# A change to a kernel

A Trainium2 kernel in raw Bass. Each change is traced through the code before it is run; then its result is given, and at the end why.

## The inputs

From the reference program:

~~~python
D_MODEL = 1024
BATCH = 1
SEQ = 256
DEPTH = 1
DEC_BATCH = 8
DEC_SEQ = 1
PAST_LEN = 2048
PAGE_SIZE = 128
A_HEADS = 8
HEAD_DIM = 64
A_WIDTH = A_HEADS * HEAD_DIM
PATTERNS = ((128, 1), (512, 4), (2048, 16))
MAX_WINDOW = 2048
BLOCK = 128
NUM_BUCKETS = 32
MAX_DISTANCE = 2048
SCALE = HEAD_DIM ** -0.5
NEG = -1e30
R_HEADS = 8
R_HEAD = 64
R_WIDTH = R_HEADS * R_HEAD
DECAY_LORA = 64
AAA_LORA = 64
GATE_LORA = 128
GN_EPS = 64e-5
N_RWKV_COLS = 3 * R_WIDTH + DECAY_LORA + AAA_LORA + GATE_LORA
N_IN_COLS = 3 * A_WIDTH + N_RWKV_COLS + 2 * D_MODEL
N_EXPERTS = 32
TOP_K = 4
D_EXPERT = D_MODEL
SWIGLU_LIMIT = 7.0
SWIGLU_ALPHA = 1.702
MOE_BLOCK = 128
RMS_EPS = 1e-6
kernel_name = 'dilated_rwkv7_moe_hybrid_step'
_drawn_inputs = setup_inputs
def setup_inputs(seed: int = 0) -> dict:
    key = jax.random.key(seed)
    ks = iter(jax.random.split(key, 40))
    nrm = lambda shape, scale: jax.random.normal(next(ks), shape, jnp.float32) * scale
    wbuf = min(MAX_WINDOW, PAST_LEN)
    L = DEPTH
    return {
        'x_prompt': nrm((BATCH, SEQ, D_MODEL), 1.0),
        'x_sample': nrm((DEC_BATCH, DEC_SEQ, D_MODEL), 1.0),
        'cache_k': nrm((L, DEC_BATCH, wbuf, A_HEADS, HEAD_DIM), 1.0),
        'cache_v': nrm((L, DEC_BATCH, wbuf, A_HEADS, HEAD_DIM), 1.0),
        'state_wkv': nrm((L, DEC_BATCH, R_HEADS, R_HEAD, R_HEAD), 0.3),
        'state_shift': nrm((L, DEC_BATCH, N_RWKV_COLS), 1.0),
        'rel_bias': nrm((NUM_BUCKETS, A_HEADS), 0.3),
        'ln1': 1.0 + nrm((L, D_MODEL), 0.01),
        'w_in': nrm((L, D_MODEL, N_IN_COLS), D_MODEL ** -0.5),
        'rwkv_mu': jax.random.uniform(next(ks), (L, N_RWKV_COLS), jnp.float32),
        'w0': jax.random.uniform(next(ks), (L, R_WIDTH), jnp.float32, -4.0, 1.0),
        'w_decay_up': nrm((L, DECAY_LORA, R_WIDTH), 0.5 * DECAY_LORA ** -0.5),
        'a0': nrm((L, R_WIDTH), 0.1),
        'w_a_up': nrm((L, AAA_LORA, R_WIDTH), AAA_LORA ** -0.5),
        'w_g_up': nrm((L, GATE_LORA, R_WIDTH), GATE_LORA ** -0.5),
        'k_k': 0.85 + nrm((L, R_WIDTH), 0.05),
        'k_a': 1.0 + nrm((L, R_WIDTH), 0.05),
        'r_k': nrm((L, R_HEADS, R_HEAD), 0.1),
        'gn_w': 1.0 + nrm((L, R_WIDTH), 0.01),
        'gn_b': nrm((L, R_WIDTH), 0.01),
        'w_branch_a': nrm((L, A_WIDTH, D_MODEL), A_WIDTH ** -0.5),
        'w_branch_b': nrm((L, R_WIDTH, D_MODEL), R_WIDTH ** -0.5),
        'w_out': nrm((L, D_MODEL, D_MODEL), D_MODEL ** -0.5),
        'ln2': 1.0 + nrm((L, D_MODEL), 0.01),
        'w_router': nrm((L, D_MODEL, N_EXPERTS), D_MODEL ** -0.5),
        'b_router': nrm((L, N_EXPERTS), 0.01),
        'w_gate_up': nrm((L, N_EXPERTS, D_MODEL, 2 * D_EXPERT), D_MODEL ** -0.5),
        'b_gate_up': nrm((L, N_EXPERTS, 2 * D_EXPERT), 0.01),
        'w_down': nrm((L, N_EXPERTS, D_EXPERT, D_MODEL), D_EXPERT ** -0.5),
        'b_down': nrm((L, N_EXPERTS, D_MODEL), 0.01),
        'ln_f': 1.0 + nrm((D_MODEL,), 0.01),
    }
def setup_inputs(seed=0):
    import zlib
    import numpy as np
    out = dict(_drawn_inputs(seed))
    spreads = {}
    factors = {'ln1': 2.77,
     'gn_w': 21.521,
     'gn_b': 36.812,
     'b_gate_up': 23.156,
     'b_down': 64.0,
     'ln_f': 166.049,
     'ln2': 4.089,
     'b_router': 4.273}
    for name, (base, spread) in spreads.items():
        noise = np.random.default_rng([zlib.crc32(name.encode()), seed]).standard_normal(out[name].shape)
        drawn = base * np.exp(spread * noise) if base else spread * noise
        out[name] = __import__('jax').numpy.asarray(drawn.astype(out[name].dtype))
    for name, factor in factors.items():
        out[name] = (out[name] * factor).astype(out[name].dtype)
    return out
~~~

## The kernel

This version passes the check below. Parts that the changes do not touch are left out, as marked.

~~~python
import concourse.bass as bass
from concourse import mybir
from contextlib import ExitStack
import numpy as np
F32 = mybir.dt.float32
I32 = mybir.dt.int32
ALU = mybir.AluOpType
ACT = mybir.ActivationFunctionType
AX = mybir.AxisListType
D = 1024
S = 256
NB = 8
T = S + NB
ROWS = [128, 128, NB]
NM = len(ROWS)
KD = D // 128
H = 8
# ... lines 18 to 22 left out
CH = 32
NCH = S // CH
NE = 32
FE = 1024
SLOT = 64
# ... lines 28 to 40 left out
def shape_constants():
# ... lines 42 to 63 left out
    for dist, rows in ((dist_p, H), (dist_s, NB * H)):
# ... lines 65 to 67 left out
        out += [hot, np.ascontiguousarray(np.broadcast_to(log, (rows, len(dist))))]
    return {"c_mats": mats, "c_hot_p": out[0], "c_log_p": out[1], "c_hot_s": out[2], "c_log_s": out[3],
            "c_own": (np.arange(128)[:, None] % 32 == np.arange(512)[None, :] // 64).astype(np.float32)}
def psum_jobs():
    jobs = ["par", "ssT"] + [f"hT{m}{g}" for m in range(NM) for g in range(2)]
# ... lines 73 to 75 left out
    jobs += [f"nk{c}" for c in range(4)] + ["qn"] + [f"kn{m}" for m in range(NM)] + pr(5)
    jobs += pr(6) + [f"vn{m}" for m in range(NM)] + ["s0", "s1"]
# ... lines 78 to 90 left out
    jobs += [f"mb{d}" for d in range(KD)]
# ... lines 92 to 97 left out
GROUPS = [2, 3, 4, 0, 1, 5, 6]
GC = 6
def build(nc, A, O):
    jobs = psum_jobs()
    assert len(set(jobs)) == len(jobs)
    bank = {j: n % 8 for n, j in enumerate(jobs)}
    turn = {j: n // 8 + 1 for n, j in enumerate(jobs)}
    BG, BU, BY, BX = [bank[j] for j in ("rk", "ro1", "ht11", "ht10")]
    BA = ((bank["ro2"], bank["ro0"]), (bank["ht01"], bank["wo11"]))
    with ExitStack() as ctx:
        def sb(name, n, dt=F32, parts=128):
            return ctx.enter_context(nc.sbuf_tensor(name, [parts, n], dt))
# ... lines 110 to 116 stand in the diff
            v = base[:, off:off + n]
            if len(dims) > 1:
                names = "abcd"[:len(dims)]
                v = v.rearrange("p (" + " ".join(names) + ") -> p " + " ".join(names),
                                **{k: d for k, d in zip(names[1:], dims[1:])})
            return v
        def bc(ap, at, n):
            ap = ap.unsqueeze(at)
            shape = list(ap.shape)
            shape[at] = n
            return ap.broadcast_to(shape)
# ... lines 128 to 160 left out
        hT = view(WORK, 17576, KD, T)
# ... lines 162 to 179 left out
        mixT = view(WORK, 17576, KD, T)
        WIN = [view(RING, 6144 * i, KD, GC * 128) for i in range(2)]
        vn = view(RING, 0, NM, 512)
        ssb = view(RING, 1536, 2, 384)
        ptb = view(RING, 2304, 2, 384)
        qB = view(RING, 6144, NB, 512)
        own = view(RING, 11776, 512)
        Kb = [view(RING, 18432 + 1536 * i, 3, 512) for i in range(2)]
        kn = view(RING, 21504, NM, 512)
        PROD = [view(RING, 10240, 3, 512), view(RING, 23040, 3, 512)]
        Vb = [view(RING, 3072, 3, 512), view(RING, 4608, 3, 512), Kb[0], view(RING, 6144, 3, 512),
              view(RING, 7680, 3, 512), Kb[1], PROD[0], PROD[1]]
        B3 = view(RING, 12288, H, 384)
        scanY = view(RING, 15360, 4 * NCH, 2 * CH)
        pts = view(RING, 15360, 3, NB, 32)
        pvm = view(RING, 15360 + 768, 2, 512)
        biasS = view(RING, 17408, NKEY)
        s64 = view(RING, 17729, NKEY)
        scs = view(RING, 18050, 3, 64)
        qn = view(RING, 17729, 512)
        X = view(RING, 18432, NM, D)
        XS = view(RING, 18432 + 3072, NM, D)
# ... lines 202 to 208 left out
        arr = [view(RING, 2048 * i, 4, 4, 128) for i in range(10)]
        natV = view(RING, 20480, 2, 512)
        natK = view(RING, 20480 + 1024, 2, 512)
        natC = view(RING, 20480 + 2048, 2, 512)
        natB = view(RING, 20480 + 3072, 2, 512)
        aA, aAT, aL1T, aL2T, aBrk, aBrb, aAuk, aA2, aA2T, aI = arr
        HG = aA2
        AV = view(RING, 2048 * 2, 4, 4, 64)
        TT = view(RING, 0, NCH, 4, 128)
        Zc = view(RING, 2048 * 2, NCH, 4, 64)
        STd = view(RING, 2048 * 3, 4, 4, 128)
        STe = view(RING, 2048 * 9, 4, 4, 128)
        stc = [view(RING, 2048 * 6 + 256 * i, 4, 64) for i in range(NCH)]
        wkvn = view(WORK, 10184, 4, 128)
        wa = view(RING, 2048 * 4, 4, D)
        wb = view(WORK, 20744, 4, D)
        wo = view(RING, 0, KD, D)
# ... lines 226 to 233 stand in the diff
        accs = view(WORK, 7144, 512)
        lnfb = view(WORK, 8168, D)
        wr = view(WORK, 9192, KD, NE)
# ... lines 237 to 243 stand in the diff
                t = view(WORK, where[0], *dims)
                where[0] += int(np.prod(dims))
                assert where[0] <= end
                return t
            return place
        place = places(9480, 10184)
        rexp = place(NM, NE)
        sel = place(2, 2, SLOT)
        selgT = place(256)
        pick = place(SLOT)
        gsT = place(NB)
        sqh = place(2, 2)
        sqs = place(1)
        rss = place(1)
        ngm = place(NM)
        gsum = place(NM)
        place = places(19688, 20448)
        posx = place(2, PASSES * NE + 2)
        gate = place(NM, NE)
        selr = place(NM, NE)
# ... lines 264 to 270 stand in the diff
        XG = [place(2, 4, 2, SLOT), view(WORK, 17576, 2, 4, 2, SLOT)]
        actT = place(4, 128)
        yS = place(512)
        selg = place(2, 128)
        npass = sb("npass", 1, I32)
        full = [sem(f"bank{b}_full") for b in range(8)]
        evac = [sem(f"bank{b}_evacuated") for b in range(8)]
        SEM = {}
        def S_(name):
            if name not in SEM:
                SEM[name] = sem(name)
            return SEM[name]
# ... lines 283 to 287 left out
        def psum(job, *dims, parts=128):
            return view(PS[bank[job]], 0, *dims)[:parts]
# ... lines 290 to 309 left out
        def _(sp):
            def load(dst, src, name):
                sp.dma_start(dst, src).then_inc(S_(name), 16)
            def wait_pe(job):
                sp.wait_ge(full[bank[job]], turn[job])
            for m in range(2):
                load(X[:, m, :], A["x_prompt"][0, m * 128:(m + 1) * 128, :], f"ld_x{m}")
            load(X[:NB, 2, :], A["x_sample"][:, 0, :], "ld_x2")
            load(C["ident"], A["c_mats"][:, 0:128], "ld_ident")
            def load_win(i, part=""):
                c0, n = {"": (0, 768), "a": (0, 384), "b": (384, 384)}[part]
                src = A["w_in"][0, :, GROUPS[i] * 768 + c0:GROUPS[i] * 768 + c0 + n].rearrange("(k p) n -> p k n", p=128)
                load(WIN[i % 2][:, :, c0:c0 + n], src, f"ld_win0{part}" if part else f"ld_win_{i % 2}")
            load_win(0, "a")
            row = lambda name, n: A[name].rearrange("l (c p) -> (l c) p", p=128)
            for name, at, n in (("ln1", P_LN1, 8), ("rwkv_mu", P_MU, CR), ("w0", P_W0, 4), ("a0", P_A0, 4),
                                ("k_k", P_KK, 4), ("k_a", P_KA, 4), ("gn_w", P_GW, 4), ("gn_b", P_GB, 4)):
                load(par[at:at + n, :], row(name, n), "ld_par")
            load(par[P_RK:P_RK + 4, :], A["r_k"][0].rearrange("(c a) d -> c (a d)", a=2), "ld_par")
            load(ss[:NB, :], A["state_shift"][0], "ld_ss")
            load_win(0, "b")
            load(WORK[:, 128:128 * len(CONST_NAMES)], A["c_mats"][:, 128:], "ld_mats")
            load_win(1)
            load(wlora[0:64, 0, :], A["w_decay_up"][0], "ld_lora")
            load(wlora[64:128, 0, :], A["w_a_up"][0], "ld_lora")
            load(wlora[:, 1, :], A["w_g_up"][0], "ld_lora")
            load(relb[:32, :], A["rel_bias"], "ld_bias")
            load(hot_p[:32], A["c_hot_p"], "ld_bias")
            load(log_p[:H], A["c_log_p"], "ld_bias")
            load(hot_s[:32], A["c_hot_s"], "ld_bias")
            load(log_s[:64], A["c_log_s"], "ld_bias")
# ... lines 341 to 344 left out
            def load_cached(dst, src, b, name):
                for t, n, first, step in cuts:
                    rows = src[0, b, first:first + step * (n - 1) + 1:step].rearrange("s h d -> s (h d)")
                    load(dst[:n, t, :], rows, name)
            def load_new(dst, new, b, name):
                load(dst[96:97, 2, :], new[b:b + 1, 2, :], name)
            def load_v(v):
                load_cached(Vb[v], A["cache_v"], v, f"ld_v{v // 4}")
                load_new(Vb[v], vn, v, f"ld_v{v // 4}")
            sp.wait_ge(S_("kv_zero"), 1)
            for b in range(2):
                load_cached(Kb[b], A["cache_k"], b, f"ld_k{b}")
            after(sp, "kn2")
            for b in range(2):
                load_new(Kb[b], kn, b, f"ld_k{b}")
            for m in range(2):
                sp.dma_start(O["pk"][0, 0, m * 128:(m + 1) * 128].rearrange("s h d -> s (h d)"), kn[:, m, :]).then_inc(S_("st_out"), 16)
            sp.dma_start(O["sk"][0, :, 0].rearrange("b h d -> b (h d)"), kn[:NB, 2, :]).then_inc(S_("st_out"), 16)
            for b in range(2, NB):
                sp.wait_ge(S_("pool_prod"), b - 1)
                load_cached(Kb[b % 2], A["cache_k"], b, f"ld_k{b % 2}")
                load_new(Kb[b % 2], kn, b, f"ld_k{b % 2}")
            after(sp, "vn2")
            load_v(0)
            load_v(1)
            for m in range(2):
                sp.dma_start(O["pv"][0, 0, m * 128:(m + 1) * 128].rearrange("s h d -> s (h d)"), vn[:, m, :]).then_inc(S_("st_out"), 16)
            sp.dma_start(O["sv"][0, :, 0].rearrange("b h d -> b (h d)"), vn[:NB, 2, :]).then_inc(S_("st_out"), 16)
            sp.wait_ge(S_("pool_prod"), NB - 1)
            load_v(2)
            sp.wait_ge(S_("pool_prod"), NB)
            for v in (3, 4, 5):
                load_v(v)
            for v in (6, 7):
                sp.wait_ge(S_("s_red"), v + 1)
                load_v(v)
            wait_pe("s7")
            sp.wait_ge(S_("st_sv"), 32)
            for vh in range(2):
                for b in range(NB):
                    p0 = vh * 64 + b * H
                    load(svec[p0:p0 + H], sv_d[b].rearrange("x (h d) -> h x d", h=H), "ld_svec")
            after(sp, "Rp11")
            load(wa, A["w_branch_a"][0].rearrange("(k p) n -> p k n", p=128), "ld_wa")
            load(wb, A["w_branch_b"][0].rearrange("(k p) n -> p k n", p=128), "ld_wb")
            after(sp, "yt7")
            load(wo, A["w_out"][0].rearrange("(k p) n -> p k n", p=128), "ld_wo")
            sp.wait_ge(S_("ld_ysn"), 16)
            for m in range(2):
                load(acc[:, m, :], A["x_prompt"][0, m * 128:(m + 1) * 128, :], "ld_acc")
# ... lines 395 to 401 stand in the diff
                load(ebias[i * NE:(i + 1) * NE, :], A["b_gate_up"][0, :, i * FE:(i + 1) * FE], "ld_ebias")
            sp.wait_ge(S_("moe_zero"), 1)
            for g in range(2):
                load(yS[g * 64:g * 64 + NE, :], A["b_down"][0, :, g * 512:(g + 1) * 512], "ld_bdown")
            wgu = A["w_gate_up"][0]
# ... lines 407 to 420 stand in the diff
            sp.wait_ge(S_("npass"), 1)
            passes = sp.value_load(npass[0:1, 0:1], min_val=1, max_val=PASSES)
            with sp.If(passes > 1):
                with sp.Fori(1, passes) as p:
                    with sp.Fori(0, NE // 4) as q:
                        first = sp.snap(q * 4)
                        load_experts(first, sp.snap(p * NE + first))
            for m in range(2):
                for g in range(2):
                    sp.wait_ge(S_("y"), 2 * m + g + 1)
                    sp.dma_start(O["yp"][0, m * 128:(m + 1) * 128, g * 512:(g + 1) * 512], acc[:, m, g * 512:(g + 1) * 512]).then_inc(S_("st_y"), 16)
            sp.wait_ge(S_("st_y"), 16 * 4)
        @block.scalar
        def _(act):
            A_ = Chain(act, "act_step")
            def evacuate(job, dst, src, func=ACT.Copy, **kw):
                take(act, job)
                A_.free(nc.scalar.activation(dst, src, func, **kw), job)
            act.wait_ge(S_("eps"), 1)
            for m in range(NM):
                n = ROWS[m]
# ... lines 442 to 444 left out
            for m in range(NM):
                n = ROWS[m]
                A_.ready(nc.scalar.activation(rs1[:n, m:m + 1], sq1[:n, m:m + 1], ACT.Sqrt, bias=eps[:n], scale=1.0 / D), "rms1", m + 1)
# ... lines 448 to 463 left out
            for c in range(4):
# ... lines 465 to 468 left out
                dst = scanX[:, c * NCH:(c + 1) * NCH, CH:2 * CH]
                A_.free(nc.scalar.activation(dst, psum(job, T)[:, 0:S].rearrange("p (a b) -> p a b", b=CH),
# ... lines 471 to 491 left out
            for m in range(NM):
                evacuate(f"kn{m}", kn[:ROWS[m], m, :], psum(f"kn{m}", 512, parts=ROWS[m]))
# ... lines 494 to 497 left out
            act.dma_start(own, A["c_own"]).then_inc(S_("ld_own"), 16)
            project(6)
            for m in range(NM):
                evacuate(f"vn{m}", vn[:ROWS[m], m, :], psum(f"vn{m}", 512, parts=ROWS[m]))
# ... lines 502 to 534 left out
            for k, dst in (("A2T", aA2T), ("LX", aAT), ("LX2", aA2), ("AV", None), ("HG", None)):
                for g, (m, pr) in enumerate(GRP):
# ... lines 537 to 541 left out
                    else:
                        evacuate(job, dst[:, g], psum(job, 4, 128))
# ... lines 544 to 571 left out
            def rms2(i):
                m = MORDER[i]
                n = ROWS[m]
                after(act, "wo2" if m == 2 else f"wo{m}1")
                A_(nc.scalar.activation(h2[:n, m, :], acc[:n, m, :], ACT.Square, accum_out=sq1[:n, m:m + 1]))
                A_.ready(nc.scalar.activation(rs1[:n, m:m + 1], sq1[:n, m:m + 1], ACT.Sqrt, bias=eps[:n], scale=1.0 / D), "rms2", i + 1)
            def h2_T(m):
                for g in range(2):
                    evacuate(f"ht{m}{g}", h2T[:, 4 * g:4 * g + 4, m * 128:m * 128 + ROWS[m]], psum(f"ht{m}{g}", 4, ROWS[m]))
# ... lines 581 to 583 left out
            act.wait_ge(S_("h2"), 1)
# ... lines 585 to 591 left out
            for i, m in enumerate(MORDER):
                n = ROWS[m]
                act.wait_ge(S_("sel_r"), i + 1)
                A_.ready(nc.scalar.activation(rexp[:n, m, :], lgt[:n, m, 0:NE], ACT.Exp, bias=ngm[:n, m:m + 1]), "r_exp", i + 1)
            act.wait_ge(S_("gate_s_full"), 1)
            for g in range(2):
                nc.scalar.activation(gsT[g * 64:g * 64 + NE], PS[BX][0:NE, 0:NB], ACT.Copy).then_inc(S_("gate_s_out"), 1)
            def gathered(P, half, count):
                act.wait_ge(S_("xg_full"), count)
                nc.scalar.activation(XG[P % 2][:, half, :, :, OWN:SLOT],
                                     PS[BX][:, :].rearrange("p (c e s) -> p c e s", c=4, e=2)[:, :, :, OWN:SLOT], ACT.Copy)\
# ... lines 603 to 611 left out
            A_(nc.scalar.activation(selgT[0:NE], PS[BY][0:NE, 0:256], ACT.Copy))
            nc.scalar.activation(selgT[64:64 + NE], PS[BY][0:NE, 0:256], ACT.Copy).then_inc(S_("selgT_out"), 1)
            act.wait_ge(S_("npass"), 1)
            nc.scalar.activation(lss[:1], lss[:1], ACT.Copy).then_inc(S_("y_out"), 1)
            passes = act.value_load(npass[0:1, 0:1], min_val=1, max_val=PASSES)
            with act.Fori(0, passes) as p:
                with act.Fori(0, NE // 4) as q:
                    for j in range(4):
                        it = act.snap(p * NE + q * 4 + j)
                        act.wait_ge(S_("gt"), it + 1)
                        nc.scalar.activation(sg, gt, ACT.Sigmoid, scale=ALPHA).then_inc(S_("sg"), 1)
                        gathered(j // 2 + 1, j % 2, it + 3)
                        act.wait_ge(S_("actT_full"), it + 1)
                        nc.scalar.activation(actT, PS[BG][:, :].rearrange("p (c s) -> p c s", c=4), ACT.Copy).then_inc(S_("actT_out"), 1)
# ... lines 626 to 632 stand in the diff
                act.wait_ge(S_("cmb_full"), m + 1)
                for g in range(2):
                    A_.ready(nc.scalar.activation(h2[:, m, g * 512:(g + 1) * 512], PS[BA[m][g]][:, :], ACT.Square, accum_out=sqh[:, m, g:g + 1]),
                             "sq_half", 2 * m + g + 1)
                act.wait_ge(S_("sq_sum"), m + 1)
                A_.ready(nc.scalar.activation(rs1[:, m:m + 1], sq1[:, m:m + 1], ACT.Sqrt, bias=eps, scale=1.0 / D), "rms3", m + 1)
                if m == 0:
                    act.wait_ge(S_("samp_ms"), 1)
                    A_.ready(nc.scalar.activation(rss, PS[BX][:, 0:1], ACT.Sqrt, bias=eps, scale=1.0 / D), "samp_rms", 1)
            for g in range(2):
                act.wait_ge(S_("y_samp"), g + 1)
# ... lines 644 to 646 left out
        def _(pool):
# ... lines 648 to 656 left out
            pool.dma_start(B3[:, :, 128:384], bass.AP(bvec_d.tensor, 127, [[NREL - 1, 128], [128 * NREL, H], [1, 256]])).then_inc(S_("ld_B3"), 16)
            pool.dma_start(B3[:, :, 0:128], bass.AP(bvec_d.tensor, 255, [[NREL - 1, 128], [128 * NREL, H], [1, 128]])).then_inc(S_("ld_B3"), 16)
# ... lines 659 to 666 left out
            sw = A["state_wkv"][0].rearrange("b h v k -> (b h) v k")
# ... lines 668 to 707 left out
        def _(dve):
# ... lines 709 to 716 left out
            for m in range(NM):
                n = ROWS[m]
# ... lines 719 to 722 left out
            for m in range(NM):
                n = ROWS[m]
# ... lines 725 to 729 left out
            V(v.memset(RING[96:128, 18432:21504], 0.0))
# ... lines 731 to 750 left out
            src, dst = scanX, scanY
            for i, reach in enumerate((1, 2, 4, 8, 16)):
                ins = tt(dst[:, :, CH:2 * CH], src[:, :, CH:2 * CH], src[:, :, CH - reach:2 * CH - reach], ALU.add)
                V.ready(ins, "scan_done", 1) if i == 4 else V(ins)
                src, dst = dst, src
# ... lines 756 to 799 left out
            def reduce_b(b):
                dve.wait_ge(S_("pool_prod"), b + 1)
                src = PROD[b % 2].rearrange("p t (h d) -> p t h d", h=H)
                V.ready(v.tensor_reduce(scs[:, :, b * H:(b + 1) * H], src, AX.X, ALU.add),
# ... lines 804 to 846 left out
            for m in range(2):
                for k, dst in (("tC", natC), ("tB", natB)):
                    take(dve, f"{k}{m}")
                    V.free(v.tensor_copy(dst[:, m, :], psum(f"{k}{m}", 512)), f"{k}{m}")
            dve.wait_ge(S_("st_out"), 16 * 6)
            def masked(kind, *pairs):
                for g, (m, pr) in enumerate(GRP):
                    job = f"{kind}{m}{pr}"
                    take(dve, job)
                    for n, (dst, mask) in enumerate(pairs):
                        ins = tt(dst[:, g], psum(job, 4, 128), bc(C[mask], 1, 4), ALU.mult)
# ... lines 858 to 908 left out
            def transfer(c):
# ... lines 910 to 915 left out
                else:
                    V.ready(v.tensor_copy(stc[0], Zc[:, 0]), "state", 1)
                    dve.sem_inc(evac[bank[job]], 1)
            def merge(k, n, d):
                take(dve, f"{k}{d}")
                w = sgT[:, n * KD + d, :]
# ... lines 922 to 951 left out
            for d in range(KD):
                merge("mb", 1, d)
                V.ready(tt(mixT[:, d, :], sgT[:, d, :], sgT[:, KD + d, :], ALU.add), "mix", d + 1)
            for t, value in ((lgt, BIG), (posx, 0.0), (yS, 0.0), (thr, 1.0), (gsamp, 0.0), (accs, 0.0)):
                V(v.memset(t, value))
            V.ready(v.memset(selgT, 0.0), "moe_zero", 1)
            def residual(m):
                n = ROWS[m]
                a = lambda g: acc[:n, m, g * 512:(g + 1) * 512]
                if m == 2:
                    take(dve, "wo2")
                    for j in range(4):
                        ins = tt(a(j % 2), PS[bank["wo2"]][32 * j:32 * j + n, :], a(j % 2), ALU.add)
# ... lines 965 to 969 left out
            def norm2(i):
                m = MORDER[i]
                n = ROWS[m]
                dve.wait_ge(S_("rms2"), i + 1)
                V(v.reciprocal(rs1[:n, m:m + 1], rs1[:n, m:m + 1]))
                V.ready(v.scalar_tensor_tensor(h2[:n, m, :], acc[:n, m, :], rs1[:n, m:m + 1], ln2b[:n], ALU.mult, ALU.mult),
                        "h2", i + 1)
            def route(i):
                m = MORDER[i]
                n = ROWS[m]
                take(dve, f"ro{m}")
                V.free(tt(lgt[:n, m, 0:NE], psum(f"ro{m}", NE, parts=n), brow_r[:n], ALU.add), f"ro{m}")
                V(v.max(max8[:n, m, :], lgt[:n, m, :]))
                V(v.match_replace(rep[:n, m, :], max8[:n, m, :], lgt[:n, m, :], NEG))
                V(v.tensor_scalar(ngm[:n, m:m + 1], max8[:n, m, 4:5], -1.0, None, ALU.mult))
# ... lines 985 to 992 left out
            def gates(i):
                m = MORDER[i]
                n = ROWS[m]
# ... lines 996 to 1000 left out
            dve.wait_ge(S_("ld_router"), 32)
# ... lines 1002 to 1008 left out
            for q in (0, 64):
                V(v.tensor_copy(gsamp[q:q + NB, 0:NE], PS[BX][q:q + NB, 64:64 + NE]))
# ... lines 1011 to 1023 left out
            V.ready(v.tensor_scalar(pick[0:2 * NE], C["ones"][0:2 * NE, 0:SLOT], chosen[0:2 * NE, 0:1], None, ALU.mult), "pick", 1)
            dve.wait_ge(S_("samp_bias"), 1)
            dve.wait_ge(S_("samp_x"), 2)
            V(tt(accs[0:NB], PS[BY][0:NB, :], accs[0:NB], ALU.add))
            V.ready(tt(accs[64:64 + NB], PS[BY][64:64 + NB, :], accs[64:64 + NB], ALU.add), "samp_out", 1)
            gates(1)
            gates(2)
            for b in range(1, PASSES):
                V(v.tensor_scalar(posx[:, :, b * NE:(b + 1) * NE], posx[:, :, 0:NE], float(-FREE * b), None, ALU.add))
            passes = dve.value_load(npass[0:1, 0:1], min_val=1, max_val=PASSES)
            with dve.Fori(0, passes) as p:
                with dve.Fori(0, NE // 2) as pair:
# ... lines 1036 to 1042 stand in the diff
                            for n in range(4):
                                v.tensor_scalar(sel[:, n // 2, n % 2, :], C["slots"][:, 0:SLOT], posx[:, n // 2, bass.ds(it + 2 + n % 2, 1)], None,
                                                ALU.is_equal).then_inc(S_("sel_next"), 1)
                        dve.wait_ge(S_("gt"), it + 1)
                        dve.wait_ge(S_("up"), it + 1)
                        v.scalar_tensor_tensor(up, up, 1.0, gt, ALU.add, ALU.mult).then_inc(S_("upgt"), 1)
                        dve.wait_ge(S_("upgt"), it + 1)
                        dve.wait_ge(S_("sg"), it + 1)
                        tt(up, up, sg, ALU.mult).then_inc(S_("act"), 1)
                        for m in range(2):
                            v.tensor_scalar(selg[:, m, :], C["slots"], posx[:, m, bass.ds(it, 1)],
                                            gate[:, m, bass.ds(ex, 1)], ALU.is_equal, ALU.mult).then_inc(S_("selg"), 1)
                        v.tensor_scalar(pick[0:2 * NE], C["ones"][0:2 * NE, 0:SLOT], chosen[0:2 * NE, bass.ds(ex + 1, 1)], None,
                                        ALU.mult).then_inc(S_("pick"), 1)
                        dve.wait_ge(S_("y_out"), it + 2)
                        dve.wait_ge(S_("samp_out"), it + 1)
                        v.scalar_tensor_tensor(accs, yS, gsamp[:, bass.ds(it, 1)], accs, ALU.mult, ALU.add).then_inc(S_("samp_out"), 1)
# ... lines 1060 to 1066 left out
            def norm3(m, g):
                a = acc[:, m, g * 512:(g + 1) * 512]
                v.scalar_tensor_tensor(a, PS[BA[m][g]][:, :], rs1[:, m:m + 1], lnfb[:, g * 512:(g + 1) * 512], ALU.mult, ALU.mult)\
# ... lines 1070 to 1084 left out
        def _(pe):
# ... lines 1086 to 1091 left out
            def transposes(job, pieces, width, parts=128):
                give(job)
                for n, src in enumerate(pieces):
                    rows = src.shape[0]
                    last = nc.tensor.transpose(PS[bank[job]][:parts, n * width:n * width + rows], src, C["ident"][:rows, :rows])
                done(last, job)
# ... lines 1098 to 1102 left out
            for m in range(NM):
                pe.wait_ge(S_("xs"), m + 1)
                for g in range(2):
                    transposes(f"hT{m}{g}", [XS[:ROWS[m], m, (4 * g + c) * 128:(4 * g + c + 1) * 128] for c in range(4)], ROWS[m])
            after(pe, "hT20", "hT21")
            def project(*groups):
                for g in groups:
                    gi = GROUPS.index(g)
                    for j in range(GC):
# ... lines 1112 to 1117 left out
                        for k in range(KD):
                            last = mm(psum(job, T), WIN[gi % 2][:, k, j * 128:(j + 1) * 128], hT[:, k, :], start=k == 0, stop=k == KD - 1)
# ... lines 1120 to 1132 left out
            for k, lo, hi, w, src in (("lw", 0, 64, 0, 12), ("la", 64, 128, 0, 12), ("lg", 0, 128, 1, 13)):
                for c in range(4):
                    give(f"{k}{c}")
                    done(mm(psum(f"{k}{c}", T), wlora[lo:hi, w, c * 128:(c + 1) * 128], xr[lo:hi, src, :], start=True, stop=True), f"{k}{c}")
# ... lines 1137 to 1141 left out
            def natural(name, at):
                for m in range(NM):
                    transposes(f"{name}{m}", [qkvT[:, at + c, m * 128:m * 128 + ROWS[m]] for c in range(4)], 128, ROWS[m])
# ... lines 1145 to 1168 left out
            for h in range(H):
# ... lines 1170 to 1190 left out
                if h == 3:
                    pe.wait_ge(S_("s_red"), NB)
                    give("sst")
                    for t in range(3):
                        last = nc.tensor.transpose(PS[bank["sst"]][:64, KO[t]:KO[t] + KT[t]], scs[:KT[t], t, :], C["ident"][:KT[t], :KT[t]])
                    done(last, "sst")
                if h == 6:
                    pe.wait_ge(S_("s_pn"), 1)
                    give("spt")
                    for t in range(3):
                        last = nc.tensor.transpose(PS[bank["spt"]][:KT[t], t * 64:t * 64 + 64], s64[:64, KO[t]:KO[t] + KT[t]], C["ident"][:64, :64])
# ... lines 1202 to 1228 left out
            def pairs(lhs, rhs):
                def fn(out, g, m, pr, hh):
                    q = slice(pr * 64, pr * 64 + 64)
                    tok = slice(m * 128, m * 128 + 128)
                    return mm(out, lhs[q, hh, tok], rhs[q, hh, tok], start=True, stop=True)
                return fn
            def prod(lhs, rhs):
                return lambda out, g, m, pr, hh: mm(out, lhs[:, g, hh, :], rhs[:, g, hh, :], start=True, stop=True)
# ... lines 1237 to 1261 left out
            def hg(out, g, m, pr, hh):
                a, b = AV[:, g, hh, :], natK[:, m, head(pr, hh)]
                both = bass.AP(a.tensor, a.offset, [list(a.ap[0]), [b.offset - a.offset, 2], [1, 64]])
# ... lines 1265 to 1294 left out
            def branch(k, d, w, src):
                give(f"{k}{d}")
                for c in range(4):
                    last = mm(psum(f"{k}{d}", T), w[:, c, d * 128:(d + 1) * 128], src[:, c, :], start=c == 0, stop=c == 3)
# ... lines 1299 to 1317 left out
            for c in range(1, NCH):
                job = f"yt{c}"
                pe.wait_ge(S_("std"), c)
                give(job)
                d = STd[:, c - 1] if c - 1 < 4 else STe[:, c - 5]
                for hh in range(4):
                    last = mm(psum(job, 4, CH)[:, hh, :], d[:, hh, :], Rp[:, hh, c * CH:(c + 1) * CH], start=True, stop=True)
                done(last, job)
            after(pe, f"st{NCH - 1}")
            transposes("wkv", [stc[NCH - 1][:, hh, :] for hh in range(4)], 128, 64)
# ... lines 1328 to 1334 stand in the diff
            for c in range(4):
                pe.wait_ge(S_("y_sq"), c + 1)
                give(f"va{c}")
                done(mm(psum(f"va{c}", T), C["head_mean"], e4w[:, c, :], start=True, stop=True), f"va{c}")
            pe.wait_ge(S_("ld_wb"), 16)
            for c in range(4):
                pe.wait_ge(S_("obT"), c + 1)
                for d in range(KD):
                    if c == 0:
                        give(f"mb{d}")
                    last = mm(psum(f"mb{d}", T), wb[:, c, d * 128:(d + 1) * 128], YT[:, c, :], start=c == 0, stop=c == 3)
                    if c == 3:
                        done(last, f"mb{d}")
            pe.wait_ge(S_("ld_wo"), 16)
            def out_projection(m, g):
                job = f"wo{m}{g}"
                give(job)
                for k in range(KD):
# ... lines 1353 to 1365 stand in the diff
                give(f"ro{m}")
                for k in range(KD):
                    last = mm(psum(f"ro{m}", NE, parts=n), h2T[:, k, m * 128:m * 128 + n], wr[:, k, :], start=k == 0, stop=k == KD - 1)
                done(last, f"ro{m}")
            give("wo2")
            for k in range(4):
                pe.wait_ge(S_("mix"), 2 * k + 2)
                for j in range(4):
                    kk, g = 2 * k + j // 2, j % 2
                    last = mm(PS[bank["wo2"]][32 * j:32 * j + NB, :], mixT[:, kk, S:T], wo[:, kk, g * 512:(g + 1) * 512],
# ... lines 1376 to 1382 stand in the diff
            out_projection(1, 0)
            h2_T(1)
            out_projection(1, 1)
            pe.wait_ge(S_("ld_router"), 32)
# ... lines 1387 to 1393 stand in the diff
                bank_free(BA[m][g])
                mm(PS[BA[m][g]][:, :], C["ident"], acc[:, m, g * 512:(g + 1) * 512], start=True, stop=False)
            open_sum(1, 0)
            open_sum(1, 1)
            h2_T(2)
            logits(1)
            open_sum(0, 0)
            pe.wait_ge(S_("gate"), 1)
            bank_free(BX)
            nc.tensor.transpose(PS[BX][0:NE, 0:NB], gate[:NB, 2, :], C["ident"][:NB, :NB])
            for g in range(2):
                last = mm(PS[BX][g * 64:g * 64 + 64, 64:64 + NE], C["idstack"][0:NB, 0:64], gate[:NB, 2, :], start=True, stop=True)
# ... lines 1406 to 1413 left out
            mm(rk[:, 1, :], C["before"], selr[:, 1, :], start=False, stop=False)
            done(mm(rk[:, 2, :], C["ones"], selr[:, 1, :], start=False, stop=True), "rk")
            open_sum(0, 1)
            pe.wait_ge(S_("gate_s_out"), 2)
            pe.wait_ge(S_("ld_bdown"), 32)
            bank_free(BY)
            for g in range(2):
                q = slice(g * 64, g * 64 + NE)
                last = mm(PS[BY][g * 64:g * 64 + NB, :], gsT[q], yS[q, :], start=True, stop=True)
            last.then_inc(S_("samp_bias"), 1)
# ... lines 1424 to 1437 stand in the diff
            bank_free(BG)
            pe.wait_ge(S_("ld_ebias"), 32)
            bias(1)
            pe.wait_ge(S_("xgT_out"), 1)
            gather(1)
            pe.wait_ge(S_("gate"), 3)
            pe.wait_ge(S_("samp_out"), 1)
            for m in range(2):
                last = nc.tensor.transpose(PS[BY][0:NE, m * 128:(m + 1) * 128], gate[:, m, :], C["ident"])
            last.then_inc(S_("gateT_full"), 1)
            def combine(it):
                pe.wait_ge(S_("selgT_out"), it + 1)
                pe.wait_ge(S_("y_out"), it + 1)
                for m in range(2):
                    for g in range(2):
                        q = slice(g * 64, g * 64 + 64)
                        mm(PS[BA[m][g]][:, :], selgT[q, m * 128:(m + 1) * 128], yS[q, :], start=False, stop=False)
            pe.wait_ge(S_("npass"), 1)
            passes = pe.value_load(npass[0:1, 0:1], min_val=1, max_val=PASSES)
            def expert(j, it, turn4):
                pe.wait_ge(S_("xgT_out"), it + 1)
# ... lines 1459 to 1474 stand in the diff
                    pe.wait_ge(S_("sel_next"), it * 2 + 4)
                pe.wait_ge(S_("xgT_out"), it + 2)
                gather(j % 2)
                pe.wait_ge(S_("act"), it + 1)
                for c in range(4):
                    last = nc.tensor.transpose(PS[BG][:, c * 128:(c + 1) * 128], up[:, c:512:4], C["ident"])
                last.then_inc(S_("actT_full"), 1)
                pe.wait_ge(S_("selg"), it * 2 + 2)
                for m in range(2):
                    last = nc.tensor.transpose(PS[BY][:, m * 128:(m + 1) * 128], selg[:, m, :], C["ident"])
# ... lines 1485 to 1501 stand in the diff
                    turn4 = pe.snap(p * (NE // 4) + q)
                    for j in range(4):
                        expert(j, pe.snap(turn4 * 4 + j), turn4)
            end = pe.snap(passes * NE)
            pe.wait_ge(S_("selgT_out"), end + 1)
            pe.wait_ge(S_("y_out"), end + 1)
            for m in range(2):
                for g in range(2):
                    q = slice(g * 64, g * 64 + 64)
                    last = mm(PS[BA[m][g]][:, :], selgT[q, m * 128:(m + 1) * 128], yS[q, :], start=False, stop=True)
                last.then_inc(S_("cmb_full"), 1)
            pe.wait_ge(S_("samp_sq"), 1)
            for g in range(2):
                last = mm(PS[BX][g * 64:g * 64 + 64, 0:1], C["idstack"][:, 0:64], sqs, start=True, stop=True)
            last.then_inc(S_("samp_ms"), 1)
_INS = ["x_prompt", "x_sample", "cache_k", "cache_v", "state_wkv", "state_shift", "rel_bias", "ln1", "w_in", "rwkv_mu",
        "w0", "w_decay_up", "a0", "w_a_up", "w_g_up", "k_k", "k_a", "r_k", "gn_w", "gn_b", "w_branch_a", "w_branch_b",
        "w_out", "ln2", "w_router", "b_router", "w_gate_up", "b_gate_up", "w_down", "b_down", "ln_f"]
_OUTS = [("yp", (1, S, D)), ("ys", (NB, 1, D)), ("pk", (1, 1, S, H, E64)), ("pv", (1, 1, S, H, E64)),
         ("pwkv", (1, 1, H, E64, E64)), ("pshift", (1, 1, RC)), ("sk", (1, NB, 1, H, E64)), ("sv", (1, NB, 1, H, E64)),
         ("swkv", (1, NB, H, E64, E64)), ("sshift", (1, NB, RC))]
def kernel(**inputs):
# ... lines 1524 to 1528 left out
    A = {n[3:]: nc.dram_tensor(n, a.shape, mybir.dt.from_np(a.dtype), kind="ExternalInput").ap() for n, a in arrays.items()}
    O = {n: nc.dram_tensor(f"out_{n}", shape, F32, kind="ExternalOutput").ap() for n, shape in _OUTS}
    build(nc, A, O)
    r = run_bass_kernel_spmd(nc, [arrays], core_ids=[0])
    return tuple(r.results[0][f"out_{n}"] for n, _ in _OUTS)
~~~

## The check

Each version is built for the chip and then run in the instruction-level simulator with its race detector on. The run must end, and the outputs must be finite and agree with the reference within bounds. A version can fail by a data race, a semaphore race, a deadlock, NaN or inf, wrong values, a read of memory that it has not written, or a refusal by the build. The simulator fills memory that was never written with NaN and refuses most reads of bytes that still belong to an earlier tile.

## Change 1, to the kernel above

~~~diff
--- before.py
+++ after.py
@@ -110,7 +110,7 @@
         def sem(name):
             return ctx.enter_context(nc.semaphore(name))
         RING = sb("ring", 24576)
-        WORK = sb("work", 28600)
+        WORK = sb("work", 28648)
         PS = [ctx.enter_context(nc.psum_tensor(f"ps{b}", [128, 512], F32)) for b in range(8)]
         def view(base, off, *dims):
             n = int(np.prod(dims))
@@ -226,8 +226,7 @@
         YT = view(WORK, 20744 + 6176, 4, T)
         e4w = view(WORK, 20744 + 4096, 4, T)
         dtmp = view(WORK, 20744 + 5152, 4, 4, 64)
-        UNIT = [view(RING, 4096 * 5, 4096), view(RING, 4096 * 4, 4096), view(RING, 4096 * 3, 4096), view(RING, 4096 * 2, 4096),
-                view(WORK, 13256, 4096), view(WORK, 24504, 4096), view(RING, 0, 4096), view(RING, 4096, 4096)]
+        UNIT = [view(RING, 8192 * 2, 8192), view(RING, 8192, 8192), view(WORK, 20456, 8192), view(RING, 0, 8192)]
         acc = view(WORK, 2792, NM, D)
         ebias = view(WORK, 5960, FE)
         gsamp = view(WORK, 6984, PASSES * NE)
@@ -237,7 +236,7 @@
         brow_r = view(WORK, 9448, NE)
         h2 = view(WORK, 10184, NM, D)
         h2T = view(WORK, 17576, KD, T)
-        ln2b = view(WORK, 20448, D)
+        ln2b = view(WORK, 13256, D)
         def places(at, end):
             where = [at]
             def place(*dims):
@@ -264,7 +263,7 @@
         lgt = place(NM, NE + 4)
         rep = place(NM, NE + 4)
         max8 = place(NM, 8)
-        place = places(20448, 24504)
+        place = places(13256, 17352)
         gt = place(512)
         up = place(512)
         sg = place(512)
@@ -395,7 +394,7 @@
             load(acc[:NB, 2, :], A["x_sample"][:, 0, :], "ld_acc")
             sp.wait_ge(S_("mix"), KD)
             load(ln2b, A["ln2"].broadcast_to([128, D]), "ld_ln2")
-            load(wr.rearrange("p (u j) e -> p u j e", j=2), A["w_router"][0].rearrange("(u p j) e -> p u j e", p=128, j=2), "ld_router")
+            load(wr.rearrange("p (u j) e -> p u j e", j=4), A["w_router"][0].rearrange("(u p j) e -> p u j e", p=128, j=4), "ld_router")
             load(brow_r, A["b_router"].broadcast_to([128, NE]), "ld_router")
             load(lnfb, A["ln_f"].unsqueeze(0).broadcast_to([128, D]), "ld_lnf")
             for i in range(2):
@@ -407,14 +406,15 @@
             wdn = A["w_down"][0]
             def load_experts(first, it):
                 for j in range(4):
-                    for u in range(6):
-                        n = 6 * j + u
-                        sp.wait_ge(S_("unit_used"), it * 6 + n + 1)
-                        if u < 4:
-                            src = wgu[bass.ds(first + j, 1), u * 256:(u + 1) * 256, :].rearrange("a (p j) n -> p (a j n)", j=2)
+                    for u in range(3):
+                        n = 3 * j + u
+                        dst = UNIT[n % 4]
+                        sp.wait_ge(S_("unit_used"), it * 3 + n + 1)
+                        if u < 2:
+                            src = wgu[bass.ds(first + j, 1), u * 512:(u + 1) * 512, :].rearrange("a (p j) n -> p (a j n)", j=4)
                         else:
-                            src = wdn[bass.ds(first + j, 1), (u - 4) * 512:(u - 3) * 512, :].rearrange("a (p j) n -> p (a j n)", j=4)
-                        sp.dma_start(UNIT[n % 8], src).then_inc(S_(f"ld_u{n % 8}"), 16)
+                            src = wdn[bass.ds(first + j, 1)].rearrange("a (p j) n -> p (a j n)", j=8)
+                        sp.dma_start(dst, src).then_inc(S_(f"ld_u{n % 4}"), 16)
             with sp.Fori(0, NE // 4) as q:
                 first = sp.snap(q * 4)
                 load_experts(first, first)
@@ -626,7 +626,7 @@
                         act.wait_ge(S_("selgT_full"), it + 1)
                         nc.scalar.activation(selgT, PS[BY][:, 0:256], ACT.Copy).then_inc(S_("selgT_out"), 1)
                         act.wait_ge(S_("samp_out"), it + 1)
-                        act.wait_ge(S_("unit_used"), it * 6 + 14)
+                        act.wait_ge(S_("unit_used"), it * 3 + 7)
                         nc.scalar.activation(yS, PS[BY][:, :], ACT.Copy).then_inc(S_("y_out"), 1)
             A_(nc.scalar.activation(lss[:1], eps[:1], ACT.Sqrt))
             for m in range(2):
@@ -1036,7 +1036,7 @@
                     for e_ in range(2):
                         ex = dve.snap(pair * 2 + e_)
                         it = dve.snap(p * NE + ex)
-                        dve.wait_ge(S_("unit_used"), it * 6 + 12)
+                        dve.wait_ge(S_("unit_used"), it * 3 + 6)
                         v.tensor_scalar(gt, PS[BG][:, :], LIMIT, None, ALU.min).then_inc(S_("gt"), 1)
                         v.tensor_scalar(up, PS[BU][:, :], LIMIT, -LIMIT, ALU.min, ALU.max).then_inc(S_("up"), 1)
                         if e_ == 0:
@@ -1328,7 +1328,7 @@
             pe.wait_ge(S_("ld_ysn"), 16)
             transposes("sy", [ysn[:NB, c * 128:(c + 1) * 128] for c in range(4)], NB)
             after(pe, "wkv", "sy")
-            pe.sem_inc(S_("unit_used"), 3)
+            pe.sem_inc(S_("unit_used"), 1)
             for c in range(4):
                 give(f"mu{c}")
                 done(mm(psum(f"mu{c}", T), C["head_mean"], YT[:, c, :], start=True, stop=True), f"mu{c}")
@@ -1353,13 +1353,11 @@
                     last = mm(psum(job, 512), mixT[:, k, m * 128:m * 128 + 128],
                               wo[:, k, g * 512:(g + 1) * 512], start=k == 0, stop=k == KD - 1)
                 done(last, job)
-            def half(rows, u, j):
-                return rows[:, u * 256 + j:u * 256 + 256:2]
             def h2_T(i):
                 m = MORDER[i]
                 pe.wait_ge(S_("h2"), i + 1)
                 for g in range(2):
-                    transposes(f"ht{m}{g}", [half(h2[:ROWS[m], m, :], 2 * g + c // 2, c % 2) for c in range(4)], ROWS[m])
+                    transposes(f"ht{m}{g}", [h2[:ROWS[m], m, g * 512 + c:(g + 1) * 512:4] for c in range(4)], ROWS[m])
             def logits(m):
                 n = ROWS[m]
                 after(pe, f"ht{m}0", f"ht{m}1")
@@ -1376,7 +1374,7 @@
                               start=k == 0, stop=k == 3)
             done(last, "wo2")
             after(pe, "ma7", "mb7")
-            pe.sem_inc(S_("unit_used"), 3)
+            pe.sem_inc(S_("unit_used"), 2)
             for g in range(2):
                 out_projection(0, g)
             h2_T(0)
@@ -1387,7 +1385,7 @@
             logits(2)
             logits(0)
             after(pe, "wo10", "wo11")
-            pe.sem_inc(S_("unit_used"), 2)
+            pe.sem_inc(S_("unit_used"), 1)
             def bank_free(b):
                 pe.wait_ge(evac[b], max(turn[j] for j in jobs if bank[j] == b))
             def open_sum(m, g):
@@ -1424,14 +1422,16 @@
             def gather(half):
                 for c in range(4):
                     for m in range(2):
-                        last = mm(PS[BX][:, c * 128:(c + 1) * 128], h2[:, m, half * 512 + (c // 2) * 256 + c % 2:half * 512 + (c // 2 + 1) * 256:2],
+                        last = mm(PS[BX][:, c * 128:(c + 1) * 128], h2[:, m, half * 512 + c:(half + 1) * 512:4],
                                   sel[:, m].rearrange("p e s -> p (e s)"), start=m == 0, stop=m == 1)
                 last.then_inc(S_("xg_full"), 1)
+            def split(rows, g):
+                return rows.rearrange("q (p g j) -> q g p j", g=2, j=4)[:, g]
             def bias(count):
                 pe.wait_ge(S_("pick"), count)
                 for i, g in ((0, 0), (1, 1), (0, 1), (1, 0)):
                     q = slice(i * NE, (i + 1) * NE)
-                    mm(PS[(BG, BU)[i]][g * 64:g * 64 + 64, :], pick[q, :], ebias[q, g * 512:(g + 1) * 512], start=True, stop=False)
+                    mm(PS[(BG, BU)[i]][g * 64:g * 64 + 64, :], pick[q, :], split(ebias[q, :], g), start=True, stop=False)
             pe.wait_ge(S_("sel"), 1)
             gather(0)
             bank_free(BU)
@@ -1459,16 +1459,16 @@
                 for k in range(KD):
                     if k == 4 and j % 2 == 0:
                         pe.wait_ge(S_("xgT_out"), it + 2)
-                    n, w0 = 6 * j + k // 2, (k % 2) * 2048
-                    if k % 2 == 0:
-                        pe.wait_ge(S_(f"ld_u{n % 8}"), turn4 * 48 + 16 * (n // 8 + 1))
+                    n, w0 = 3 * j + k // 4, (k % 4) * 2048
+                    if k % 4 == 0:
+                        pe.wait_ge(S_(f"ld_u{n % 4}"), turn4 * 48 + 16 * (n // 4 + 1))
                     h_, c_ = k // 4, k % 4
                     lhs = XG[j // 2][:, h_, c_, j % 2, :]
                     for bnk, base in ((BG, 0), (BU, 1024)):
                         for g in range(2):
                             last = mm(PS[bnk][g * 64:g * 64 + 64, :], lhs,
-                                      UNIT[n % 8][:, w0 + base + g * 512:w0 + base + (g + 1) * 512], start=False, stop=k == KD - 1)
-                    if k % 2:
+                                      split(UNIT[n % 4][:, w0 + base:w0 + base + 1024], g), start=False, stop=k == KD - 1)
+                    if k % 4 == 3:
                         last.then_inc(S_("unit_used"), 1)
                 combine(it)
                 if j % 2 == 0:
@@ -1485,17 +1485,15 @@
                 last.then_inc(S_("selgT_full"), 1)
                 pe.wait_ge(S_("selgT_out"), it + 2)
                 pe.wait_ge(S_("actT_out"), it + 1)
+                n = 3 * j + 2
+                pe.wait_ge(S_(f"ld_u{n % 4}"), turn4 * 48 + 16 * (n // 4 + 1))
                 for k in range(KD):
-                    n = 6 * j + 4 + k // 4
-                    if k % 4 == 0:
-                        pe.wait_ge(S_(f"ld_u{n % 8}"), turn4 * 48 + 16 * (n // 8 + 1))
                     h_, c_ = k // 4, k % 4
                     lhs = actT[:, c_, h_ * 64:h_ * 64 + 64]
                     for g in range(2):
-                        w0 = (k % 4) * 1024 + g * 512
-                        last = mm(PS[BY][g * 64:g * 64 + 64, :], lhs, UNIT[n % 8][:, w0:w0 + 512], start=k == 0, stop=k == KD - 1)
-                    if k % 4 == 3:
-                        last.then_inc(S_("unit_used"), 1)
+                        w0 = k * 1024 + g * 512
+                        last = mm(PS[BY][g * 64:g * 64 + 64, :], lhs, UNIT[n % 4][:, w0:w0 + 512], start=k == 0, stop=k == KD - 1)
+                last.then_inc(S_("unit_used"), 1)
                 bias(it + 2)
             with pe.Fori(0, passes) as p:
                 with pe.Fori(0, NE // 4) as q:
~~~

### Trace

1. Hunks in order.
- WORK grows from 28600 to 28648 floats.
- UNIT changes from eight 4096-float slots to four of 8192: RING 16384, RING 8192, WORK 20456, RING 0.
- `ln2b` moves from WORK 20448 to 13256.
- The gt/up/sg/XG[0]/actT/yS/selg group moves to 13256..17352.
- The `wr` load uses j=4.
- `load_experts` loads three units per expert on `ld_u0..3`.
- ACT's wait on `unit_used` becomes `it * 3 + 7`, and DVE's `it * 3 + 6`.
- PE's early increments become 1, 2, 1 (were 3, 3, 2).
- `half` goes; `h2_T` and `gather` take stride-4 columns of h2.
- `split` is new and serves the bias and gate/up moving operands.
- The expert loops are re-indexed, and the down projection uses one unit.

2. Space. RING is 98304 bytes and WORK 114592, sum 212896; `npass` adds 4, or 32 if padded. The total is 212900 to 212928. The Trainium skill's SBUF page gives about 208 KiB usable, which is 212992 taken exactly. At least 64 bytes remain on the printed allocations. Further allocations could only sit in left-out lines. The sum fits, narrowly.

3. Does the moved group fit? gt 13256, up 13768, sg 14280, XG[0] 14792 (1024 long), actT 15816, yS 16328, selg 16840..17096. That is below 17352, so the assertion holds. h2 ends at 10184+3072 = 13256, touching but not overlapping. XG[1] at 17576..18600 stays clear. The posx group ends by 20448 and UNIT[2] starts at 20456, ending at 28648, the end of WORK.

4. Is 13256..17352 free when the new tenants arrive? The old fifth unit was written there once PE had reached `pe.sem_inc(S_("unit_used"), 3)`, after PE's waits on mix 8 and on ma7/mb7. Now `ln2b` is loaded after `sp.wait_ge(S_("mix"), KD)`, and the yS memset follows the DVE merge loop that makes mix 8. Each merge takes its PSUM jobs, so the ma and mb matmuls are finished, and DVE's reads of sgT are finished by then. No printed line uses the range later for an old purpose. Some earlier views of it are left out; the printed ordering shows no conflict.

5. `ln2b` covers 13256..14280, which is exactly gt and up. Its last reads are the `norm2` operations on DVE, and the first `gt` write is in the DVE loop afterwards, through the V chain and after waits that depend on h2. yS lies outside ln2b, so the memset and the b_down load do not collide with that DMA. Closed.

6. When may each weight slot first be filled? Unit 0 needs `unit_used >= 1`, given after wkv and sy; it covers RING 16384..24576, the two old slots released at that same point. Unit 1 (RING 8192..16384) and unit 2 need 2 and 3; those arrive with the increment of 2 behind mix 8, ma7 and mb7. That covers wa at RING 8192..12288, and the old third slot is merely released later. Unit 2 spans wb (20744..24840), e4w, dtmp and YT (26920..27976): their matmul readers end by mb7. Unit 3 (RING 0..8192 = wo) needs 4, given after wo10 and wo11 are evacuated; wo2 is issued earlier on PE, and matmuls complete in order. Closed.

7. Slot reuse. Global unit N = it*3+n waits for N+1. Early increments total 4, so consumption of unit N-4 brings the count to 4+(N-4)+1 = N+1. N=4 (slot 0) waits for 5, reached after expert 0's k=3. At q=1, first=4: it*3 = 12, n=0 waits for 13; unit 8 was the 9th consumed, 4+9 = 13. The last, N=95, waits for 96; unit 91 is the 92nd, 4+92 = 96. Twelve units per four experts is a multiple of four, so `n % 4` is the global slot, across passes too.

8. Load semaphores. Each slot gets three loads per q, so `turn4 * 48 + 16 * (n // 4 + 1)` is right. j=0: n=0,1,2 wait for 16. j=1: n=3 waits for 16, n=4,5 for 32. j=3: n=9,10,11 wait for 48. A second load on one slot semaphore starts only after PE consumed the first, and PE had waited for its full count. The skill's warning on DMAs sharing a semaphore in flight does not bite.

9. Cross-engine counts. After expert it's gate/up: 4+3it+2 = 3it+6, DVE's wait. After its down projection: 3it+7, ACT's wait before reading BY. The increments are on the matmul with k=3, k=7 and the last down matmul, hence completion increments. Can SP, PE and the others block? Expert 1 needs units 3, 4, 5. Unit 3 has its early credit; 4 and 5 wait on units 0 and 1, used in expert 0. Router, bias and b_down loads precede the experts on SP, so unit 3's wait blocks nothing PE needs first. No cycle.

10. Contraction layout of x. `wr` partition p, index 4u+j holds row 512u+4p+j. `h2_T` piece c of g puts column 512g+4p+c on partition p at k = 4g+c. `gather` puts 512*half+4p+c at chunk c. Gate/up unit u, block j holds row 512u+4p+j, and PE uses n = 3j+k//4, w0 = (k%4)*2048. With k = 4h+c both sides name 512h+4p+c. Block 3 ends at 6144+2048 = 8192. All agree.

11. Hidden feature layout. `split` turns 1024 columns into (p, g, j), column 8p+4g+j; output column 4p+j in partition half g then holds feature 8p+4g+j. Bias uses the same split on gate and up. `up[:, c:512:4]` transposes to partition p with feature 8p+4h+c. The down unit with j=8 puts row 8p+j at j*1024, and PE reads k*1024 with k = 4h+c, row 8p+4h+c. Agreement again; the end is 7168+1024 = 8192.

12. Is the split operand legal? It has one partition step plus steps (8, 128) and (1, 4): 512 elements into one 512-column bank. The skill's operand pages allow such free-dimension steps. Out is [64, 512] while the operand is [q, 128, 4]; element counts are equal, but whether the builder demands equal ranks is not shown. The `both` pattern in `hg` has two free dimensions too, although its use is left out. The stride-4 slices give 128 columns each. A 32 KiB run per partition keeps descriptors at 128 per DMA, far below the limit.

13. Are removed names missed? `half` as a function served `h2_T`; the other printed uses are parameters of that name. `split` is defined before `bias` runs. UNIT indices are all modulo 4.

14. Weighing. Counts, layouts and first-use orders all close. The riskiest new access is the load of unit 2 over wb and the old workspace, closed by `after(pe, "ma7", "mb7")` followed by the increment of 2. What remains is the thin space margin and the rank of the split operand. The forecast is a pass.

Verdict before the run: it passes the check (chance of passing: 83 in 100).

### Result

The version was refused by the build.

~~~text
AssertionError: ran out of SBUF while allocating tensor work (dt.float32[128, 28648]); need 114592B, have 114528B (base=114816, top=229344)
  line 1529, in kernel: build(nc, A, O)
  line 113, in build: WORK = sb("work", 28648)
  line 109, in sb: return ctx.enter_context(nc.sbuf_tensor(name, [parts, n], dt))
~~~

## Trying a fix

The allocator has 114528 bytes left when it reaches `WORK` (229344 minus 114816), and 28648 floats need 114592, 64 too many. `WORK = sb("work", 28648)` set it off. Step 2 counted only the printed allocations; RING's 98304 bytes do not explain the whole base. `npass` also comes after `WORK`, so filling all 114528 would fail next. The repair must end `UNIT[2]` within the former 28600 floats, at 20408..28600. That cuts into the posx group, which ends at 20444 if `PASSES` is 5, the most that the 160 floats from `gsamp` to `accs` allow. Moving `rep`, 3*36 = 108 floats, behind `selg` ends that group at 20336; `rep` then occupies 17096..17204, below 17352. All four slots keep 8192 floats.

~~~diff
--- before.py
+++ after.py
@@ -111,5 +111,5 @@
             return ctx.enter_context(nc.semaphore(name))
         RING = sb("ring", 24576)
-        WORK = sb("work", 28648)
+        WORK = sb("work", 28600)
         PS = [ctx.enter_context(nc.psum_tensor(f"ps{b}", [128, 512], F32)) for b in range(8)]
         def view(base, off, *dims):
@@ -227,5 +227,5 @@
         e4w = view(WORK, 20744 + 4096, 4, T)
         dtmp = view(WORK, 20744 + 5152, 4, 4, 64)
-        UNIT = [view(RING, 8192 * 2, 8192), view(RING, 8192, 8192), view(WORK, 20456, 8192), view(RING, 0, 8192)]
+        UNIT = [view(RING, 8192 * 2, 8192), view(RING, 8192, 8192), view(WORK, 20408, 8192), view(RING, 0, 8192)]
         acc = view(WORK, 2792, NM, D)
         ebias = view(WORK, 5960, FE)
@@ -257,10 +257,9 @@
         ngm = place(NM)
         gsum = place(NM)
-        place = places(19688, 20448)
+        place = places(19688, 20408)
         posx = place(2, PASSES * NE + 2)
         gate = place(NM, NE)
         selr = place(NM, NE)
         lgt = place(NM, NE + 4)
-        rep = place(NM, NE + 4)
         max8 = place(NM, 8)
         place = places(13256, 17352)
@@ -272,4 +271,5 @@
         yS = place(512)
         selg = place(2, 128)
+        rep = place(NM, NE + 4)
         npass = sb("npass", 1, I32)
         full = [sem(f"bank{b}_full") for b in range(8)]
~~~

`WORK` returns to the size that passed, so it and `npass` fit. `rep` is written by DVE in `route`, after its merges, in space that the old fifth unit could already take after ma7 and mb7. `UNIT[2]` now reaches 20408..20456 after the same point; an earlier tenant there in a left-out line is a small risk. The larger one is the rank of the `split` operand, which the refusal hid. A pass is likely. Chance of passing: 83 in 100.

The patched version passed the check.

The run confirms that 28600 floats of `WORK` fit and that four 8192-float units work with `UNIT[2]` at 20408 and `rep` behind `selg`; the patched version was not run on a chip. The patch cures the fault and gives up no part of the change. The two moves were not tested apart, and `PASSES` = 5 is inferred from view spacing. The try says that `UNIT[2]` "must" end within 28600 floats, which is too strict: by the message `WORK` could take up to 28632 floats, less what `npass` and any later allocation need, and 28600 was the size already known to fit.

## Why change 1 failed

The deciding rule is the allocator's own limit, which comes from the build's message: an allocation must fit in what remains after every earlier one and below the top, and the Trainium skill's SBUF page gives only an approximate usable size. Before the change, `WORK` at 28600 floats ended with its last eight-slot unit, 24504..28600, and left 128 bytes behind it for `npass`.

On a chip. The build refuses this version, so no program exists and nothing reaches a chip.

The trace in hindsight. Step 2 went wrong. It used "212992 taken exactly" and concluded "The sum fits, narrowly", although the SBUF page writes "≈208 KiB usable". An approximate figure was made an exact limit, and the 160 bytes below it that RING and WORK do not get were taken as zero.

The printed code gave the warning. The passing RING and WORK sum to 212704, 288 below the nominal limit, and change 1 adds 192. Only 96 bytes would remain before `npass`, a margin that the approximate figure cannot support. The exact shortfall appears only through the message.

Step 14 named the thin margin among what remained but did not reopen step 2, and its forecast of a pass was wrong. The counts in steps 7 to 9 agree with the code, and so do the layouts in steps 10 and 11. The patched version keeps that counting and those layouts, and the check accepted them. Step 12's doubt about operand rank is answered the same way: the patched version keeps `split`.

To carry over. When a change enlarges an SBUF tensor in a kernel within a few hundred bytes of the nominal 208 KiB, treat that figure as approximate: the allocator here offered 160 bytes less to RING and WORK, so a computed margin of 64 to 96 bytes is no evidence of fit.
